# A change to a kernel

A Trainium2 kernel in Tile. Each change is traced through the code before it is run; then its result is given, and at the end why.

## The inputs

From the reference program:

~~~python
D_MODEL = 1024
BATCH = 1
SEQ = 2048
DEPTH = 2
N_A_LAYERS = DEPTH // 2
N_B_LAYERS = DEPTH - N_A_LAYERS
GLA_HEADS = 4
GLA_KEY_DIM = D_MODEL // 2
GLA_VAL_DIM = D_MODEL
GLA_HEAD_K = GLA_KEY_DIM // GLA_HEADS
GLA_HEAD_V = GLA_VAL_DIM // GLA_HEADS
GLA_GATE_RANK = 16
GLA_GATE_NORMALIZER = 16.0
GLA_CHUNK = 64
GLA_SPLITS = [GLA_KEY_DIM, 2 * GLA_KEY_DIM, 2 * GLA_KEY_DIM + GLA_VAL_DIM, 2 * GLA_KEY_DIM + 2 * GLA_VAL_DIM]
GLA_IN_DIM = 2 * GLA_KEY_DIM + 2 * GLA_VAL_DIM + GLA_GATE_RANK
SB_HEADS = 16
SB_HEAD_DIM = D_MODEL // SB_HEADS
SB_WIDTH = SB_HEADS * SB_HEAD_DIM
SB_QBLOCK = 128
RMS_EPS = 1e-6
kernel_name = 'yoco_gla_stickbreaking_adaln'
_first_inputs = setup_inputs
_narrow_inputs = setup_inputs
~~~

The reference program's inputs, by name, type and shape:

~~~text
x: float32 [1, 2048, 1024]
c: float32 [1, 1024]
norm_gain: float32 [2, 1024]
w_ada: float32 [2, 1024, 3072]
b_ada: float32 [2, 3072]
gla_w_in: float32 [1, 1024, 3088]
gla_w_gk2: float32 [1, 16, 512]
gla_b_gk: float32 [1, 512]
gla_o_gain: float32 [1, 256]
gla_w_out: float32 [1, 1024, 1024]
kv_gain: float32 [1024]
kv_w_ada: float32 [1024, 2048]
kv_b_ada: float32 [2048]
w_kv: float32 [1024, 2048]
sb_w_in: float32 [1, 1024, 2048]
sb_w_out: float32 [1, 1024, 1024]
final_gain: float32 [1024]
~~~

## The kernel

This version passes the check below. Lines that stand in the diff are not repeated here, as marked.

~~~python
from contextlib import ExitStack
import numpy as np
import concourse.bass as bass
import concourse.tile as tile
from concourse import mybir
from concourse._compat import with_exitstack
F32 = mybir.dt.float32
F32R = mybir.dt.float32r
AF = mybir.ActivationFunctionType
ALU = mybir.AluOpType
PSUM = bass.MemoryType.PSUM
DRAM = bass.MemoryType.DRAM
P = 128
D = 1024
KT = D // P
SEQ = 2048
TG = 512
NG = SEQ // TG
GH = 4
GV = 256
SBP = 8
EPS = 1e-6
GN = 16.0
QS = 128.0 ** -0.5
SCALE_B = 64.0 ** -0.5
@with_exitstack
# ... lines 27 to 41 stand in the diff
    def t4(name, shape, dt=F32):
        return m4.tile(shape, dt, tag="m4", name=name)
    def tact(name):
# ... lines 45 to 50 stand in the diff
                            fill=0.0, base=0, channel_multiplier=1)
    mean_d = cpool.tile([P, P], F32, tag="mean_d", name="mean_d")
    nc.vector.memset(mean_d, 1.0 / D)
    mean_v = cpool.tile([P, P], F32, tag="mean_v", name="mean_v")
    nc.vector.memset(mean_v, 1.0 / GV)
    ones = cpool.tile([P, 1], F32, tag="ones", name="ones")
    nc.vector.memset(ones, 1.0)
    epsc = cpool.tile([P, 1], F32, tag="epsc", name="epsc")
    nc.vector.memset(epsc, EPS)
    def vec(name, n):
        t = cpool.tile([P, n], F32, tag=name, name=f"v_{name}")
        nc.sync.dma_start(t, I[name])
        return t
    c_col = vec("c", KT)
    s_col = cpool.tile([P, KT], F32, tag="s_col", name="s_col")
    nc.scalar.activation(s_col, c_col, AF.Sigmoid)
    nc.vector.tensor_tensor(s_col, s_col, c_col, op=ALU.mult)
    b_ada = vec("b_ada", 48)
    norm_gain = vec("norm_gain", 16)
    kv_b_ada = vec("kv_b_ada", 16)
    kv_gain = vec("kv_gain", KT)
# ... lines 72 to 112 stand in the diff
        r = t2(f"r_{name}")
        q = t2(f"rq_{name}")
        nc.scalar.activation(r, ms, AF.Ln, bias=epsc)
        nc.scalar.activation(r, r, AF.Exp, scale=-0.5)
        nc.scalar.activation(q, r, AF.Square)
        nc.vector.scalar_tensor_tensor(q, ms, epsc, q, op0=ALU.add, op1=ALU.mult)
        nc.vector.tensor_scalar(q, q, -0.5, 1.5, op0=ALU.mult, op1=ALU.add)
        nc.vector.tensor_tensor(r, r, q, op=ALU.mult)
        return r
    def sumsq(name, xs):
        acc = t2(f"ss_{name}")
        for i, x in enumerate(xs):
            if i == 0:
                nc.scalar.activation(acc, x, AF.Square)
            else:
                s = t2(f"sq_{name}_{i}")
                nc.scalar.activation(s, x, AF.Square)
                nc.vector.tensor_tensor(acc, acc, s, op=ALU.add)
        return acc
    def split(dst, src):
        nc.scalar.activation(dst[:, 0], src, AF.Copy)
# ... lines 134 to 139 stand in the diff
                raw = wraw.tile([P, D], F32, tag="wraw", name=f"wa_{name}_{j}_{kt}")
                nc.sync.dma_start(raw, w[kt * P:(kt + 1) * P, (j0 + j) * D:(j0 + j + 1) * D])
                s = s_col[:, kt:kt + 1]
                if kt == 0:
# ... lines 144 to 155 stand in the diff
        return a, cond[:, 0:8]
# ... lines 157 to 163 stand in the diff
            t = t4(f"x_{g}_{i}", [P, 2, TG])
# ... lines 165 to 176 stand in the diff
            xn = t2(f"xn_{g}_{kt}")
            nc.vector.tensor_tensor(xn, xs[kt], r, op=ALU.mult)
            nc.scalar.activation(xn, xn, AF.Identity, bias=b[:, kt:kt + 1], scale=a[:, kt:kt + 1])
            split(h, xn)
            hs.append(h)
        return hs
    masks = t4("masks", [P, 2, TG])
    nc.gpsimd.memset(masks, 1.0)
    nc.gpsimd.memset(masks[:, 0].rearrange("p (c t) -> p c t", t=64)[:, :, 0:1], 0.0)
    nc.gpsimd.memset(masks[:, 1].rearrange("p (c t) -> p c t", t=128)[:, :, 0:1], 0.0)
    state = t4("state", [P, GH, GV])
    nc.gpsimd.memset(state, 0.0)
    lrw = cpool.tile([P, KT, 32], F32R, tag="lrw", name="lrw")
    gk2 = cpool.tile([32, 512], F32, tag="gk2", name="gk2")
    def gate_weights():
        raw = m2.tile([P, KT, 16], F32, tag="m2", name="lrw_raw")
        nc.sync.dma_start(raw, I["w_lr"])
        nc.scalar.activation(lrw[:, :, 0:16], raw, AF.Copy)
# ... lines 195 to 387 stand in the diff
        nc.vector.scalar_tensor_tensor(L.k[B, 0], pk[A], bk[A], L.k[A, 0].bitcast(F32),
# ... lines 389 to 499 stand in the diff
        for f in range(KT):
# ... lines 501 to 515 stand in the diff
def _blocks(w, n):
    w = np.asarray(w)
    return np.ascontiguousarray(w.reshape(KT, P, w.shape[1] // n, n).transpose(2, 1, 0, 3))
def _pair(a, b, n=P):
    return np.ascontiguousarray(np.concatenate([_blocks(a, n), _blocks(b, n)], axis=3))
def layout(inp):
    inp = {k: np.asarray(v) for k, v in inp.items()}
    wi = inp["gla_w_in"][0]
    kd = 512
    return {
        "x": np.ascontiguousarray(inp["x"][0].reshape(NG, TG, KT, P).transpose(0, 3, 2, 1)),
        "c": _col(inp["c"]),
        "b_ada": _col(inp["b_ada"]),
        "norm_gain": _col(inp["norm_gain"]),
        "kv_b_ada": _col(inp["kv_b_ada"]),
        "kv_gain": _col(inp["kv_gain"]),
        "final_gain": _col(inp["final_gain"]),
        "b_gk": _col(inp["gla_b_gk"]),
        "o_gain": _col(inp["gla_o_gain"]),
        "w_ada": inp["w_ada"],
        "kv_w_ada": inp["kv_w_ada"],
        "w_kq": _pair(wi[:, kd:2 * kd], wi[:, 0:kd]),
        "w_v": _blocks(wi[:, 2 * kd:2 * kd + D], 256),
        "w_g": _blocks(wi[:, 2 * kd + D:2 * kd + 2 * D], 256),
        "w_lr": _blocks(wi[:, 2 * kd + 2 * D:], 16)[0],
        "w_gk2": inp["gla_w_gk2"][0],
        "w_out0": _blocks(inp["gla_w_out"][0], 256),
        "w_kv": _pair(inp["w_kv"][:, :D], inp["w_kv"][:, D:]),
        "w_qg": _pair(inp["sb_w_in"][0][:, :D], inp["sb_w_in"][0][:, D:]),
        "w_out1": _blocks(inp["sb_w_out"][0], 256),
    }
def kernel(**inputs):
    import concourse.bacc as _bacc
    from concourse.bass_utils import run_bass_kernel_spmd as _run
    nc = _bacc.Bacc("TRN2", target_bir_lowering=False, num_devices=1)
    arrays, I = {}, {}
    for name, a in layout(inputs).items():
        arrays[f"in_{name}_dram"] = a = np.ascontiguousarray(a)
        I[name] = nc.dram_tensor(f"in_{name}_dram", a.shape, mybir.dt.from_np(a.dtype), kind="ExternalInput").ap()
    O = {"y": nc.dram_tensor("out_y_dram", (NG, P, KT, TG), F32, kind="ExternalOutput").ap()}
    with tile.TileContext(nc) as tc:
        yoco_kernel(tc, I, O)
    r = _run(nc, [arrays], core_ids=[0])
    y = r.results[0]["out_y_dram"]
    return np.ascontiguousarray(y.transpose(0, 3, 2, 1).reshape(1, SEQ, D))
~~~

## The check

Each version is built for the chip and then run in the instruction-level simulator with its race detector on. The run must end, and the outputs must be finite and agree with the reference within bounds. A version can fail by a data race, a semaphore race, a deadlock, NaN or inf, wrong values, a read of memory that it has not written, or a refusal by the build. The simulator fills memory that was never written with NaN and refuses most reads of bytes that still belong to an earlier tile. Tile gives a tile its slot at its first write; tiles of one tag take their slots in the order in which the code first writes them, while other ready work may be reordered; a deadlock over slots is found when the kernel is built.

## Change 1, to the kernel above

~~~diff
--- before.py
+++ after.py
@@ -27,15 +27,15 @@
 def yoco_kernel(ctx: ExitStack, tc: tile.TileContext, I: dict, O: dict):
     nc = tc.nc
     cpool = ctx.enter_context(tc.tile_pool(name="cpool", bufs=1))
-    act = ctx.enter_context(tc.tile_pool(name="act", bufs=14))
+    act = ctx.enter_context(tc.tile_pool(name="act", bufs=16))
     wraw = ctx.enter_context(tc.tile_pool(name="wraw", bufs=3))
     wsp = ctx.enter_context(tc.tile_pool(name="wsp", bufs=10))
     m4 = ctx.enter_context(tc.tile_pool(name="m4", bufs=12))
-    m2 = ctx.enter_context(tc.tile_pool(name="m2", bufs=20))
+    m2 = ctx.enter_context(tc.tile_pool(name="m2", bufs=18))
     pl = ctx.enter_context(tc.tile_pool(name="pl", bufs=2, space=PSUM))
-    pz = ctx.enter_context(tc.tile_pool(name="pz", bufs=3, space=PSUM))
+    pz = ctx.enter_context(tc.tile_pool(name="pz", bufs=2, space=PSUM))
     pw = ctx.enter_context(tc.tile_pool(name="pw", bufs=2, space=PSUM))
-    po = ctx.enter_context(tc.tile_pool(name="po", bufs=1, space=PSUM))
+    po = ctx.enter_context(tc.tile_pool(name="po", bufs=2, space=PSUM))
     dram = ctx.enter_context(tc.tile_pool(name="dram", bufs=1, space=DRAM))
     def t2(name, dt=F32):
         return m2.tile([P, TG], dt, tag="m2", name=name)
@@ -45,6 +45,7 @@
         return act.tile([P, 2, TG], F32R, tag="act", name=name)
     def bank(pool, name):
         return pool.tile([P, 512], F32, tag=pool.name, name=name)
+    ctx.enter_context(tc.manual_schedule(engines={mybir.EngineType.PE}))
     ident = cpool.tile([P, P], F32, tag="ident", name="ident")
     nc.gpsimd.memset(ident, 1.0)
     nc.gpsimd.affine_select(ident, ident, pattern=[[-1, P]], compare_op=ALU.is_equal,
@@ -72,41 +73,56 @@
     final_gain = vec("final_gain", KT)
     b_gk = vec("b_gk", GH)
     o_gain = vec("o_gain", 2)
-    def load_w(name, src, scale=None, bias_acc=None):
+    mods = {}
+    def load_half(name, src, hf):
+        raw = wraw.tile([P, 4, 256], F32, tag="wraw", name=f"wr_{name}_{hf}")
+        nc.sync.dma_start(raw, src[:, 4 * hf:4 * hf + 4, :])
+        hi = wsp.tile([P, 4, 256], F32R, tag="wsp", name=f"wh_{name}_{hf}")
+        lo = wsp.tile([P, 4, 256], F32R, tag="wsp", name=f"wl_{name}_{hf}")
+        return raw, hi, lo
+    def load_split(name, src):
         out = []
         for hf in range(2):
-            raw = wraw.tile([P, 4, 256], F32, tag="wraw", name=f"wr_{name}_{hf}")
-            nc.sync.dma_start(raw, src[:, 4 * hf:4 * hf + 4, :])
-            hi = wsp.tile([P, 4, 256], F32R, tag="wsp", name=f"wh_{name}_{hf}")
-            lo = wsp.tile([P, 4, 256], F32R, tag="wsp", name=f"wl_{name}_{hf}")
-            if scale is None:
-                nc.scalar.activation(hi, raw, AF.Copy)
-                nc.vector.tensor_tensor(lo, raw, hi.bitcast(F32), op=ALU.subtract)
-            else:
-                acc, shift = bias_acc
-                for j in range(4):
-                    kt = 4 * hf + j
-                    s = scale[:, kt:kt + 1]
-                    nc.scalar.activation(hi[:, j], raw[:, j], AF.Copy, scale=s)
-                    nc.vector.scalar_tensor_tensor(lo[:, j], raw[:, j], s, hi[:, j].bitcast(F32),
-                                                   op0=ALU.mult, op1=ALU.subtract)
-                    b = shift[:, kt:kt + 1]
-                    if kt == 0:
-                        nc.vector.tensor_scalar(acc, raw[:, j], b, None, op0=ALU.mult)
-                    else:
-                        nc.vector.scalar_tensor_tensor(acc, raw[:, j], b, acc,
-                                                       op0=ALU.mult, op1=ALU.add)
+            raw, hi, lo = load_half(name, src, hf)
+            nc.scalar.activation(hi, raw, AF.Copy)
+            nc.vector.tensor_tensor(lo, raw, hi.bitcast(F32), op=ALU.subtract)
+            out += [(hi[:, j], lo[:, j]) for j in range(4)]
+        return out
+    def load_scaled(name, src, out, mod, acc):
+        a, b = mod
+        for hf in range(2):
+            raw, hi, lo = load_half(name, src, hf)
+            out += [(hi[:, j], lo[:, j]) for j in range(4)]
             for j in range(4):
-                out.append((hi[:, j], lo[:, j]))
-        return out
-    def mm3(out, w, blk, x, n=KT):
-        for kt in range(n):
+                kt = 4 * hf + j
+                s = a[:, kt:kt + 1]
+                nc.scalar.activation(hi[:, j], raw[:, j], AF.Copy, scale=s)
+                nc.vector.scalar_tensor_tensor(lo[:, j], raw[:, j], s, hi[:, j].bitcast(F32),
+                                               op0=ALU.mult, op1=ALU.subtract)
+                s = b[:, kt:kt + 1]
+                if kt == 0:
+                    nc.vector.tensor_scalar(acc, raw[:, j], s, None, op0=ALU.mult)
+                else:
+                    nc.vector.scalar_tensor_tensor(acc, raw[:, j], s, acc, op0=ALU.mult, op1=ALU.add)
+                yield
+    def mm3(out, w, blk, x, order=range(KT), first=True, last=True):
+        end = len(order) - 1
+        for i, kt in enumerate(order):
             hi, lo = w[kt]
             hi = hi[:, blk * P:(blk + 1) * P]
             lo = lo[:, blk * P:(blk + 1) * P]
-            nc.tensor.matmul(out, hi, x[kt][:, 0], start=kt == 0, stop=False)
+            nc.tensor.matmul(out, hi, x[kt][:, 0], start=first and i == 0, stop=False)
             nc.tensor.matmul(out, hi, x[kt][:, 1], start=False, stop=False)
-            nc.tensor.matmul(out, lo, x[kt][:, 0], start=False, stop=kt == n - 1)
+            nc.tensor.matmul(out, lo, x[kt][:, 0], start=False, stop=last and i == end)
+            yield
+    def run(gen):
+        for _ in gen:
+            pass
+    def alongside(main, side, every=1):
+        for i, _ in enumerate(main):
+            if i % every == every - 1:
+                next(side, None)
+        run(side)
     def rstd(name, sq, mean):
         ms = bank(po, f"ms_{name}")
         nc.tensor.matmul(ms, mean, sq, start=True, stop=True)
@@ -134,6 +150,7 @@
         nc.vector.tensor_tensor(dst[:, 1], src, dst[:, 0].bitcast(F32), op=ALU.subtract)
     def ada(name, w, b, j0, n):
         cond = cpool.tile([P, 8 * n], F32, tag=f"cond_{name}", name=f"cond_{name}")
+        mods[name] = cond
         for j in range(n):
             acc = t4(f"aa_{name}_{j}", [P, D])
             for kt in range(KT):
@@ -144,12 +161,13 @@
                     nc.vector.tensor_scalar(acc, raw, s, None, op0=ALU.mult)
                 else:
                     nc.vector.scalar_tensor_tensor(acc, raw, s, acc, op0=ALU.mult, op1=ALU.add)
+                yield
             pc = bank(pl, f"pc_{name}_{j}")
             for f in range(8):
                 nc.tensor.matmul(pc[:, f:f + 1], acc[:, f * P:(f + 1) * P], ones, start=True, stop=True)
             nc.vector.tensor_tensor(cond[:, 8 * j:8 * j + 8], pc[:, 0:8],
                                     b[:, 8 * (j0 + j):8 * (j0 + j) + 8], op=ALU.add)
-        return cond
+            yield
     def modulation(name, gain, cond):
         a = cpool.tile([P, KT], F32, tag=f"a_{name}", name=f"a_{name}")
         nc.vector.scalar_tensor_tensor(a, cond[:, 8:16], 1.0, gain, op0=ALU.add, op1=ALU.mult)
@@ -157,7 +175,6 @@
     x1_d = [dram.tile([P, KT, TG], F32, tag=f"x1_{g}", name=f"x1_{g}") for g in range(NG)]
     xn_d = [dram.tile([P, KT, 2, TG], F32, tag=f"xn_{g}", name=f"xn_{g}") for g in range(NG)]
     og_d = [dram.tile([P, SBP, TG], F32, tag=f"og_{g}", name=f"og_{g}") for g in range(NG)]
-    mods = {}
     def load_x(g):
         xs = []
         for i in range(4):
@@ -165,12 +182,8 @@
             nc.sync.dma_start(t, I["x"][g][:, 2 * i:2 * i + 2, :])
             xs += [t[:, 0], t[:, 1]]
         return xs
-    def normed(g, xs):
-        r = rstd(f"x{g}", sumsq(f"x{g}", xs), mean_d)
-        if g == 0:
-            cond = ada("l0", I["w_ada"][0], b_ada, 0, 2)
-            mods["l0"] = modulation("l0", norm_gain[:, 0:8], cond)
-        a, b = mods["l0"]
+    def modulated(g, xs, r):
+        a, b = mods["l0m"]
         hs = []
         for kt in range(KT):
             h = tact(f"h_{g}_{kt}")
@@ -195,193 +208,273 @@
         nc.vector.tensor_tensor(lrw[:, :, 16:32], raw, lrw[:, :, 0:16].bitcast(F32), op=ALU.subtract)
         nc.sync.dma_start(gk2[0:16], I["w_gk2"])
         nc.sync.dma_start(gk2[16:32], I["w_gk2"])
-    def gla_gate(g, hs):
-        pr = bank(pl, f"plr_{g}")
+    def gate_low_rank(T):
+        pr = bank(po, f"plr_{T.g}")
         for kt in range(KT):
-            nc.tensor.matmul(pr[0:32], lrw[:, kt], hs[kt][:, 0], start=kt == 0, stop=False)
-            nc.tensor.matmul(pr[0:32], lrw[:, kt], hs[kt][:, 1], start=False, stop=kt == KT - 1)
-        lr = t2(f"lr_{g}")
-        nc.vector.tensor_copy(lr[0:32], pr[0:32])
-        return lr
-    def gla_head(g, h, hs, lr):
-        u = bank(pz, f"u_{g}_{h}")
-        nc.tensor.matmul(u, gk2[:, h * P:(h + 1) * P], lr[0:32], start=True, stop=True)
+            nc.tensor.matmul(pr[0:32], lrw[:, kt], T.hs[kt][:, 0], start=kt == 0, stop=False)
+            nc.tensor.matmul(pr[0:32], lrw[:, kt], T.hs[kt][:, 1], start=False, stop=kt == KT - 1)
+        T.lr = t2(f"lr_{T.g}")
+        nc.vector.tensor_copy(T.lr[0:32], pr[0:32])
+    def gate(T, h):
+        n = f"{T.g}_{h}"
+        u = bank(po, f"u_{n}")
+        nc.tensor.matmul(u, gk2[:, h * P:(h + 1) * P], T.lr[0:32], start=True, stop=True)
         bg = b_gk[:, h:h + 1]
-        gk = t2(f"gk_{g}_{h}")
-        e = t2(f"e_{g}_{h}")
+        gk = t2(f"gk_{n}")
+        e = t2(f"e_{n}")
         nc.vector.tensor_scalar(gk, u, bg, 0.0, op0=ALU.add, op1=ALU.min)
         nc.scalar.activation(e, u, AF.Abs, bias=bg)
         nc.scalar.activation(e, e, AF.Exp, scale=-1.0)
         nc.scalar.activation(e, e, AF.Ln, bias=1.0)
         nc.vector.tensor_tensor(gk, gk, e, op=ALU.subtract)
         b64 = e
-        b128 = t2(f"b128_{g}_{h}")
+        b128 = t2(f"b128_{n}")
         nc.vector.tensor_tensor_scan(b64, masks[:, 0], gk, 0.0, ALU.mult, ALU.add)
         nc.vector.tensor_tensor_scan(b128, masks[:, 1], gk, 0.0, ALU.mult, ALU.add)
         b64c = b64.rearrange("p (c t) -> p c t", t=64)
         b128c = b128.rearrange("p (c t) -> p c t", t=128)
-        wkq = load_w(f"kq{g}_{h}", I["w_kq"][h])
-        wv = load_w(f"v{g}_{h}", I["w_v"][h])
-        pk = bank(pl, f"pk_{g}_{h}")
-        mm3(pk, wkq, 0, hs)
-        bl = m2.tile([P, 8], F32, tag="bl", name=f"bl_{g}_{h}", bufs=2)
+        bl = m2.tile([P, 8], F32, tag="bl", name=f"bl_{n}", bufs=2)
         nc.vector.tensor_scalar(bl[:, 0:4], b128c[:, :, 127], 1.0 / GN, None, op0=ALU.mult)
         nc.vector.tensor_scalar(bl[:, 4:8], b64c[:, 0::2, 63], 1.0 / GN, None, op0=ALU.mult)
-        ke = gk
-        nc.scalar.activation(ke, b64, AF.Exp, scale=-1.0 / GN)
-        kf = t2(f"kf_{g}_{h}")
-        kn = t2(f"kn_{g}_{h}")
+        G = Piece()
+        G.ke, G.kf, G.kn, G.qe, G.qf = gk, t2(f"kf_{n}"), t2(f"kn_{n}"), b64, b128
+        nc.scalar.activation(G.ke, b64, AF.Exp, scale=-1.0 / GN)
         for s in range(4):
-            nc.scalar.activation(kf[:, s * P:(s + 1) * P], b128[:, s * P:(s + 1) * P], AF.Exp,
+            nc.scalar.activation(G.kf[:, s * P:(s + 1) * P], b128[:, s * P:(s + 1) * P], AF.Exp,
                                  bias=bl[:, s:s + 1], scale=-1.0 / GN)
-            nc.scalar.activation(kn[:, s * 64:(s + 1) * 64], b64c[:, 2 * s, :], AF.Exp,
+            nc.scalar.activation(G.kn[:, s * 64:(s + 1) * 64], b64c[:, 2 * s, :], AF.Exp,
                                  bias=bl[:, 4 + s:5 + s], scale=-1.0 / GN)
-        qe = b64
-        qf = b128
-        nc.scalar.activation(qe, b64, AF.Exp, scale=1.0 / GN)
-        nc.scalar.activation(qf, b128, AF.Exp, scale=1.0 / GN)
-        dec = m2.tile([P, 4], F32, tag="dec", name=f"dec_{g}_{h}", bufs=2)
-        nc.scalar.activation(dec, bl[:, 0:4], AF.Exp)
-        nc.vector.tensor_tensor(ke, pk, ke, op=ALU.mult)
-        nc.vector.tensor_tensor(kf, pk, kf, op=ALU.mult)
-        nc.vector.tensor_tensor(kn[:, 0:256].rearrange("p (c t) -> p c t", t=64),
-                                pk.rearrange("p (c t) -> p c t", t=64)[:, 0::2, :],
-                                kn[:, 0:256].rearrange("p (c t) -> p c t", t=64), op=ALU.mult)
-        pq = bank(pl, f"pq_{g}_{h}")
-        mm3(pq, wkq, 1, hs)
-        nc.vector.scalar_tensor_tensor(qe, pq, QS, qe, op0=ALU.mult, op1=ALU.mult)
-        nc.vector.scalar_tensor_tensor(qf, pq, QS, qf, op0=ALU.mult, op1=ALU.mult)
-        v = t4(f"v_{g}_{h}", [P, 4, GV])
+        nc.scalar.activation(G.qe, b64, AF.Exp, scale=1.0 / GN)
+        nc.scalar.activation(G.qf, b128, AF.Exp, scale=1.0 / GN)
+        G.dec = m2.tile([P, 4], F32, tag="dec", name=f"dec_{n}", bufs=3)
+        nc.scalar.activation(G.dec, bl[:, 0:4], AF.Exp)
+        T.G[h] = G
+    def qkv(T, h):
+        n = f"{T.g}_{h}"
+        G = T.G[h]
+        wv = load_split(f"v{n}", I["w_v"][h])
+        wkq = load_split(f"kq{n}", I["w_kq"][h])
+        G.v = t4(f"v_{n}", [P, 4, GV])
         for half in range(2):
-            pv = bank(pl, f"pv_{g}_{h}_{half}")
+            pv = bank(pl, f"pv_{n}_{half}")
             for s in range(2):
                 tb = 2 * half + s
                 o = pv[:, s * GV:(s + 1) * GV]
                 for kt in range(KT):
                     hi, lo = wv[kt]
-                    xh = hs[kt][:, 0, tb * P:(tb + 1) * P]
-                    xl = hs[kt][:, 1, tb * P:(tb + 1) * P]
+                    xh = T.hs[kt][:, 0, tb * P:(tb + 1) * P]
+                    xl = T.hs[kt][:, 1, tb * P:(tb + 1) * P]
                     nc.tensor.matmul(o, xh, hi, start=kt == 0, stop=False)
                     nc.tensor.matmul(o, xh, lo, start=False, stop=False)
                     nc.tensor.matmul(o, xl, hi, start=False, stop=kt == KT - 1)
-            nc.scalar.activation(v[:, 2 * half:2 * half + 2], pv, AF.Copy)
-        psc = bank(pw, f"psc_{g}_{h}")
+                    if kt % 2:
+                        yield
+            nc.scalar.activation(G.v[:, 2 * half:2 * half + 2], pv, AF.Copy)
+        pk = bank(pl, f"pk_{n}")
+        yield from mm3(pk, wkq, 0, T.hs)
+        nc.vector.tensor_tensor(G.ke, pk, G.ke, op=ALU.mult)
+        kn = G.kn[:, 0:256].rearrange("p (c t) -> p c t", t=64)
+        nc.vector.tensor_tensor(kn, pk.rearrange("p (c t) -> p c t", t=64)[:, 0::2, :], kn, op=ALU.mult)
+        nc.vector.tensor_tensor(G.kf, pk, G.kf, op=ALU.mult)
+        pq = bank(pl, f"pq_{n}")
+        yield from mm3(pq, wkq, 1, T.hs)
+        nc.vector.scalar_tensor_tensor(G.qe, pq, QS, G.qe, op0=ALU.mult, op1=ALU.mult)
+        nc.vector.scalar_tensor_tensor(G.qf, pq, QS, G.qf, op0=ALU.mult, op1=ALU.mult)
+    def gla(T, h):
+        n = f"{T.g}_{h}"
+        G = T.G.pop(h)
+        psc = bank(pw, f"psc_{n}")
         for s in range(4):
             c0 = s * P
-            nc.tensor.matmul(psc[:, c0:c0 + P], ke[:, c0:c0 + P], qe[:, c0:c0 + P], start=True, stop=True)
-            nc.tensor.matmul(psc[0:64, c0 + 64:c0 + P], kn[:, s * 64:(s + 1) * 64],
-                             qe[:, c0 + 64:c0 + P], start=True, stop=True)
-        sc = t2(f"sc_{g}_{h}")
+            nc.tensor.matmul(psc[:, c0:c0 + P], G.ke[:, c0:c0 + P], G.qe[:, c0:c0 + P], start=True, stop=True)
+            nc.tensor.matmul(psc[0:64, c0 + 64:c0 + P], G.kn[:, s * 64:(s + 1) * 64],
+                             G.qe[:, c0 + 64:c0 + P], start=True, stop=True)
+            yield
+        sc = t2(f"sc_{n}")
         nc.scalar.activation(sc, psc, AF.Copy)
         sc3 = sc.rearrange("p (c t) -> p c t", t=P)
         nc.gpsimd.affine_select(sc3, sc3, pattern=[[0, 4], [1, P]], compare_op=ALU.is_ge,
                                 fill=0.0, base=0, channel_multiplier=-1)
-        pkt = bank(pw, f"pkt_{g}_{h}")
+        pkt = bank(pw, f"pkt_{n}")
         for s in range(4):
-            nc.tensor.transpose(pkt[:, s * P:(s + 1) * P], kf[:, s * P:(s + 1) * P], ident)
-        kt_ = t2(f"kft_{g}_{h}")
-        nc.vector.tensor_copy(kt_, pkt)
-        pos = [bank(pz, f"po_{g}_{h}_{v2}") for v2 in range(2)]
+            nc.tensor.transpose(pkt[:, s * P:(s + 1) * P], G.kf[:, s * P:(s + 1) * P], ident)
+        kft = t2(f"kft_{n}")
+        nc.vector.tensor_copy(kft, pkt)
+        yield
+        yield
+        yield
+        pos = [bank(pz, f"po_{n}_{v2}") for v2 in range(2)]
         st = state[:, h]
         for s in range(4):
             for v2 in range(2):
                 o = pos[v2][:, s * P:(s + 1) * P]
-                nc.tensor.matmul(o, v[:, s, v2 * P:(v2 + 1) * P], sc[:, s * P:(s + 1) * P],
+                nc.tensor.matmul(o, G.v[:, s, v2 * P:(v2 + 1) * P], sc[:, s * P:(s + 1) * P],
                                  start=True, stop=False)
-                nc.tensor.matmul(o, st[:, v2 * P:(v2 + 1) * P], qf[:, s * P:(s + 1) * P],
+                nc.tensor.matmul(o, st[:, v2 * P:(v2 + 1) * P], G.qf[:, s * P:(s + 1) * P],
                                  start=False, stop=True)
-            pst = bank(pw, f"pst_{g}_{h}_{s}")
-            nc.tensor.matmul(pst[:, 0:GV], kt_[:, s * P:(s + 1) * P], v[:, s], start=True, stop=True)
-            nc.vector.scalar_tensor_tensor(st, st, dec[:, s:s + 1], pst[:, 0:GV],
+            pst = bank(pw, f"pst_{n}_{s}")
+            nc.tensor.matmul(pst[:, 0:GV], kft[:, s * P:(s + 1) * P], G.v[:, s], start=True, stop=True)
+            nc.vector.scalar_tensor_tensor(st, st, G.dec[:, s:s + 1], pst[:, 0:GV],
                                            op0=ALU.mult, op1=ALU.add)
-        r = rstd(f"o{g}_{h}", sumsq(f"o{g}_{h}", pos), mean_v)
-        on = t4(f"on_{g}_{h}", [P, 2, TG])
+            yield
+            yield
+        ss = sumsq(f"o{n}", pos)
+        yield
+        yield
+        yield
+        yield
+        r = rstd(f"o{n}", ss, mean_v)
+        on = t4(f"on_{n}", [P, 2, TG])
         for v2 in range(2):
             nc.vector.scalar_tensor_tensor(on[:, v2], pos[v2], o_gain[:, v2:v2 + 1], r,
                                            op0=ALU.mult, op1=ALU.mult)
-        return on
-    def gla_out_gate(g, h, hs, on):
-        wg = load_w(f"g{g}_{h}", I["w_g"][h])
-        ogs = []
+        T.on[h] = on
+        yield
+    def out_gate(T, h):
+        n = f"{T.g}_{h}"
+        wg = load_split(f"g{n}", I["w_g"][h])
         for v2 in range(2):
-            pg = bank(pl, f"pg_{g}_{h}_{v2}")
-            mm3(pg, wg, v2, hs)
-            sg = t2(f"sg_{g}_{h}_{v2}")
+            pg = bank(pl, f"pg_{n}_{v2}")
+            yield from mm3(pg, wg, v2, T.hs)
+            sg = t2(f"sg_{n}_{v2}")
             nc.scalar.activation(sg, pg, AF.Sigmoid)
             nc.vector.tensor_tensor(sg, pg, sg, op=ALU.mult)
+            T.sg[h, v2] = sg
+    def gated(T, h):
+        on = T.on.pop(h)
+        for v2 in range(2):
+            sg = T.sg.pop((h, v2))
             nc.vector.tensor_tensor(sg, on[:, v2], sg, op=ALU.mult)
-            og = tact(f"og_{g}_{h}_{v2}")
+            og = tact(f"og_{T.g}_{h}_{v2}")
             split(og, sg)
-            ogs.append(og)
-        return ogs
-    def gla_out(g, ogs):
-        if g == 0:
-            mods["g0"] = ada("g0", I["w_ada"][0], b_ada, 2, 1)
-        gate = mods["g0"]
-        x1s = []
+            T.og.append(og)
+    def out_proj(T):
+        g = T.g
+        gt = mods["g0"]
+        T.x1 = []
         for fp in range(4):
-            w = load_w(f"o{g}_{fp}", I["w_out0"][fp])
+            w = load_split(f"o{g}_{fp}", I["w_out0"][fp])
             x1 = t4(f"x1_{g}_{fp}", [P, 2, TG])
             nc.sync.dma_start(x1, I["x"][g][:, 2 * fp:2 * fp + 2, :])
             for j in range(2):
                 f = 2 * fp + j
                 py = bank(pl, f"py_{g}_{f}")
-                mm3(py, w, j, ogs)
-                nc.vector.scalar_tensor_tensor(x1[:, j], py, gate[:, f:f + 1], x1[:, j],
+                yield from mm3(py, w, j, T.og)
+                nc.vector.scalar_tensor_tensor(x1[:, j], py, gt[:, f:f + 1], x1[:, j],
                                                op0=ALU.mult, op1=ALU.add)
-                x1s.append(x1[:, j])
+                T.x1.append(x1[:, j])
             nc.sync.dma_start(x1_d[g][:, 2 * fp:2 * fp + 2, :], x1)
-        r = rstd(f"y{g}", sumsq(f"y{g}", x1s), mean_d)
+    def normed_out(T):
+        g = T.g
+        ss = sumsq(f"y{g}", T.x1)
+        for _ in range(16):
+            yield
+        r = rstd(f"y{g}", ss, mean_d)
         for f in range(KT):
-            nc.vector.tensor_tensor(x1s[f], x1s[f], r, op=ALU.mult)
+            nc.vector.tensor_tensor(T.x1[f], T.x1[f], r, op=ALU.mult)
             xn = tact(f"x1n_{g}_{f}")
-            split(xn, x1s[f])
+            split(xn, T.x1[f])
             nc.sync.dma_start(xn_d[g][:, f], xn.bitcast(F32))
-    def layer0():
-        hs = normed(0, load_x(0))
-        gate_weights()
-        for g in range(NG):
-            lr = gla_gate(g, hs)
-            ons = [gla_head(g, h, hs, lr) for h in range(GH)]
-            ogs = []
-            for h in range(GH):
-                ogs += gla_out_gate(g, h, hs, ons[h])
-            gla_out(g, ogs)
-            if g == 1:
-                cond = ada("kv", I["kv_w_ada"], kv_b_ada, 0, 2)
-                mods["kv"] = modulation("kv", kv_gain, cond)
-            if g == 2:
-                cond = ada("l1", I["w_ada"][1], b_ada[:, 24:48], 0, 3)
-                mods["l1"] = modulation("l1", norm_gain[:, 8:16], cond)
-                mods["g1"] = cond[:, 16:24]
-            if g + 1 < NG:
-                hs = normed(g + 1, load_x(g + 1))
+            yield
     class Piece:
         pass
-    def pair_weights(p):
+    def start_group(g):
+        T = Piece()
+        T.g, T.G, T.on, T.sg, T.og = g, {}, {}, {}, []
+        T.x = load_x(g)
+        T.ss = sumsq(f"x{g}", T.x)
+        return T
+    def chain(*gens):
+        for x in gens:
+            yield from x
+    def call(f, *a):
+        f(*a)
+        yield
+    def layer0():
+        T = start_group(0)
+        r = rstd("x0", T.ss, mean_d)
+        gate_weights()
+        run(ada("l0", I["w_ada"][0], b_ada, 0, 2))
+        mods["l0m"] = modulation("l0", norm_gain[:, 0:8], mods["l0"])
+        T.hs = modulated(0, T.x, r)
+        after = iter(())
+        slow = chain(ada("g0", I["w_ada"][0], b_ada, 2, 1))
+        for g in range(NG):
+            gate_low_rank(T)
+            gate(T, 0)
+            alongside(qkv(T, 0), chain(after, call(gate, T, 1)), 1)
+            for h in range(1, GH):
+                side = chain(gla(T, h - 1), call(gate, T, h + 1) if h + 1 < GH else ())
+                alongside(qkv(T, h), side, 1)
+                alongside(out_gate(T, h - 1), slow if g else chain(slow), 1 if g else 1)
+                gated(T, h - 1)
+            side = gla(T, GH - 1)
+            if g + 1 < NG:
+                N = start_group(g + 1)
+            alongside(out_gate(T, GH - 1), side, 1)
+            gated(T, GH - 1)
+            if g + 1 < NG:
+                r = rstd(f"x{g + 1}", N.ss, mean_d)
+                N.hs = modulated(g + 1, N.x, r)
+            run(out_proj(T))
+            after = normed_out(T)
+            if g == 0:
+                slow = ada("kv", I["kv_w_ada"], kv_b_ada, 0, 2)
+            if g == 1:
+                mods["kvm"] = modulation("kv", kv_gain, mods["kv"])
+                slow = ada("l1", I["w_ada"][1], b_ada[:, 24:48], 0, 3)
+            if g == 2:
+                mods["l1m"] = modulation("l1", norm_gain[:, 8:16], mods["l1"])
+                mods["g1"] = mods["l1"][:, 16:24]
+                slow = iter(())
+            if g + 1 < NG:
+                T = N
+        run(after)
+    A, B = slice(0, 64), slice(64, 128)
+    def new_weights(p):
         W = Piece()
-        accs = [m2.tile([P, 256], F32, tag="wacc", name=f"wacc_{p}_{i}", bufs=2) for i in range(2)]
-        W.kv = load_w(f"kv{p}", I["w_kv"][p], mods["kv"][0], (accs[0], mods["kv"][1]))
-        W.qg = load_w(f"qg{p}", I["w_qg"][p], mods["l1"][0], (accs[1], mods["l1"][1]))
-        pb = bank(pl, f"pb_{p}")
-        W.bias = m2.tile([P, 4], F32, tag="wbias", name=f"wbias_{p}", bufs=2)
-        for i in range(4):
-            nc.tensor.matmul(pb[:, i:i + 1], accs[i // 2][:, (i % 2) * P:(i % 2 + 1) * P], ones,
-                             start=True, stop=True)
-        nc.vector.tensor_copy(W.bias, pb[:, 0:4])
+        W.acc = t2(f"wacc_{p}").rearrange("p (i f) -> p i f", i=2)
+        W.w, W.bias = {}, [None, None]
         return W
-    def pair_linear(p, g, W, prev):
+    def pair_weights(p, W, i):
+        which, m = (("w_kv", "kvm"), ("w_qg", "l1m"))[i]
+        W.w[which] = []
+        return load_scaled(f"{which}{p}", I[which][p], W.w[which], mods[m], W.acc[:, i])
+    def pair_bias(p, W, i):
+        if W.bias[i] is None:
+            pb = bank(pl, f"pb_{p}_{i}")
+            W.bias[i] = m2.tile([P, 2], F32, tag="wbias", name=f"wbias_{p}_{i}", bufs=4)
+            for j in range(2):
+                nc.tensor.matmul(pb[:, j:j + 1], W.acc[:, i, j * P:(j + 1) * P], ones,
+                                 start=True, stop=True)
+            nc.vector.tensor_copy(W.bias[i], pb[:, 0:2])
+        return W.bias[i][:, 0:1], W.bias[i][:, 1:2]
+    LIN_STEPS = 4 * KT
+    def pair_linear(p, g, W, Ls):
         L = Piece()
+        prev = Ls[g - 1] if g else None
+        Ls.append(L)
         xs = []
         for kt in range(KT):
             x = tact(f"xb_{p}_{g}_{kt}")
             nc.sync.dma_start(x.bitcast(F32), xn_d[g][:, kt])
             xs.append(x)
         n = f"{p}_{g}"
-        bk, bv, bq, bgt = [W.bias[:, i:i + 1] for i in range(4)]
-        A, B = slice(0, 64), slice(64, 128)
+        pv = bank(pl, f"lv_{n}")
+        yield from mm3(pv, W.w["w_kv"], 1, xs)
+        bk, bv = pair_bias(p, W, 0)
+        vt = t2(f"vt_{n}")
+        nc.scalar.activation(vt, pv, AF.Identity, bias=bv)
+        L.last = m2.tile([P, 1], F32, tag="vlast", name=f"vl_{n}", bufs=2)
+        nc.gpsimd.tensor_copy(L.last, vt[:, TG - 1:TG])
+        dv = t2(f"dv_{n}")
+        nc.vector.tensor_tensor(dv[:, 1:], vt[:, 1:], vt[:, 0:TG - 1], op=ALU.subtract)
+        if prev is None:
+            nc.gpsimd.tensor_copy(dv[:, 0:1], vt[:, 0:1])
+        else:
+            nc.gpsimd.tensor_tensor(dv[:, 0:1], vt[:, 0:1], prev.last, op=ALU.subtract)
         pk = bank(pl, f"lk_{n}")
-        mm3(pk, W.kv, 0, xs)
+        yield from mm3(pk, W.w["w_kv"], 0, xs)
         L.k = t4(f"k_{n}", [P, 2, TG], F32R)
         nc.scalar.activation(L.k[A, 0], pk[A], AF.Identity, bias=bk[A])
         nc.scalar.activation(L.k[B, 1], pk[B], AF.Identity, bias=bk[B])
@@ -389,111 +482,118 @@
                                        op0=ALU.add, op1=ALU.subtract)
         nc.vector.scalar_tensor_tensor(L.k[A, 1], pk[B], bk[B], L.k[B, 1].bitcast(F32),
                                        op0=ALU.add, op1=ALU.subtract)
-        pv = bank(pl, f"lv_{n}")
-        mm3(pv, W.kv, 1, xs)
-        vt = m2.tile([P, TG + 1], F32, tag="vt", name=f"vt_{n}", bufs=2)
-        nc.scalar.activation(vt[:, 1:], pv, AF.Identity, bias=bv)
-        if prev is None:
-            nc.gpsimd.memset(vt[:, 0:1], 0.0)
-        else:
-            nc.gpsimd.tensor_copy(vt[:, 0:1], prev.vt[:, TG:TG + 1])
-        L.vt = vt
-        dv = t2(f"dv_{n}")
-        nc.vector.tensor_tensor(dv, vt[:, 1:], vt[:, 0:TG], op=ALU.subtract)
-        pd = bank(pl, f"pd_{n}")
-        for s in range(4):
-            nc.tensor.transpose(pd[:, s * P:(s + 1) * P], dv[:, s * P:(s + 1) * P], ident)
-        L.v = t4(f"v2_{n}", [P, 4, 2, 2, 64], F32R)
-        pd4 = pd.rearrange("p (s h d) -> p s h d", s=4, h=2)
-        nc.scalar.activation(L.v[:, :, :, 0], pd4, AF.Copy)
-        nc.vector.tensor_tensor(L.v[:, :, :, 1], pd4, L.v[:, :, :, 0].bitcast(F32), op=ALU.subtract)
         pq = bank(pl, f"lq_{n}")
-        mm3(pq, W.qg, 0, xs)
+        yield from mm3(pq, W.w["w_qg"], 0, xs)
+        bq, bgt = pair_bias(p, W, 1)
         L.q = t4(f"q_{n}", [P, 2, TG], F32R)
         L.ql = t2(f"ql_{n}", F32R)
         nc.scalar.activation(L.q[A, 0], pq[A], AF.Identity, bias=bq[A])
         nc.scalar.activation(L.q[B, 1], pq[B], AF.Identity, bias=bq[B])
-        nc.scalar.activation(L.q[B, 0], pq[A], AF.Identity, bias=bq[A])
-        nc.scalar.activation(L.q[A, 1], pq[B], AF.Identity, bias=bq[B])
+        nc.gpsimd.dma_start(L.q[B, 0].bitcast(F32), L.q[A, 0].bitcast(F32))
+        nc.gpsimd.dma_start(L.q[A, 1].bitcast(F32), L.q[B, 1].bitcast(F32))
         nc.vector.scalar_tensor_tensor(L.ql[A], pq[A], bq[A], L.q[A, 0].bitcast(F32),
                                        op0=ALU.add, op1=ALU.subtract)
         nc.vector.scalar_tensor_tensor(L.ql[B], pq[B], bq[B], L.q[B, 1].bitcast(F32),
                                        op0=ALU.add, op1=ALU.subtract)
         pg = bank(pl, f"lg_{n}")
-        mm3(pg, W.qg, 1, xs)
+        for i, _ in enumerate(mm3(pg, W.w["w_qg"], 1, xs)):
+            yield
+            if i == 5:
+                pd = bank(pl, f"pd_{n}")
+                for s in range(4):
+                    nc.tensor.transpose(pd[:, s * P:(s + 1) * P], dv[:, s * P:(s + 1) * P], ident)
+                L.v = t4(f"v2_{n}", [P, 4, 2, 2, 64], F32R)
+                pd4 = pd.rearrange("p (s h d) -> p s h d", s=4, h=2)
+                nc.scalar.activation(L.v[:, :, :, 0], pd4, AF.Copy)
+                nc.vector.tensor_tensor(L.v[:, :, :, 1], pd4, L.v[:, :, :, 0].bitcast(F32), op=ALU.subtract)
         L.g = t2(f"g_{n}")
         nc.scalar.activation(L.g, pg, AF.Sigmoid, bias=bgt)
         nc.vector.scalar_tensor_tensor(L.g, pg, bgt, L.g, op0=ALU.add, op1=ALU.mult)
-        return L
-    def attention(p, g, Ls):
-        L = Ls[g]
-        og = t2(f"oB_{p}_{g}")
-        for h in range(2):
+    class Unit:
+        def __init__(self, p, g, h, c, Ls, before):
+            self.p, self.g, self.h, self.c = p, g, h, c
+            self.Ls, self.before = Ls, before
+            self.diag = c == g
+            self.n = f"{p}_{g}_{h}_{c}"
+            self.S, self.split = [], []
+        def scores(self, tb):
+            L, h, diag = self.Ls[self.g], self.h, self.diag
+            k = self.Ls[self.c].k
+            mine = slice(64 * h, 64 * h + 64)
+            w = (tb + 1) * P if diag else TG
+            tcol = slice(tb * P, (tb + 1) * P)
+            z = bank(pz, f"z_{self.n}_{tb}")[:, 0:w]
+            nc.tensor.matmul(z, L.q[:, h, tcol], k[:, h, 0:w], start=True, stop=False)
+            nc.tensor.matmul(z, L.ql[mine, tcol], k[mine, h, 0:w], start=False, stop=True)
+            s_ = t2(f"S_{self.n}_{tb}")
+            s = s_[:, 0:w]
+            nc.scalar.activation(s, z, AF.Sigmoid, scale=SCALE_B)
+            nc.scalar.activation(z, z, AF.Sigmoid, scale=-SCALE_B)
+            if diag:
+                nc.gpsimd.affine_select(s[:, w - P:], s[:, w - P:], pattern=[[-1, P]],
+                                        compare_op=ALU.is_gt, fill=0.0, base=0, channel_multiplier=1)
+            nc.vector.tensor_tensor_scan(s[:, ::-1], z[:, ::-1], s[:, ::-1],
+                                         0.0 if diag else self.before.S[tb][:, 0:1], ALU.mult, ALU.add)
+            self.S.append(s_)
+        def turn(self, sb):
+            t0 = sb if self.diag else 0
+            pt = bank(pw, f"pt_{self.n}_{sb}")
+            for tb in range(t0, 4):
+                nc.tensor.transpose(pt[:, tb * P:(tb + 1) * P], self.S[tb][:, sb * P:(sb + 1) * P], ident)
+            hi = t2(f"sh_{self.n}_{sb}", F32R)[:, t0 * P:]
+            lo = t2(f"sl_{self.n}_{sb}", F32R)[:, t0 * P:]
+            nc.scalar.activation(hi, pt[:, t0 * P:], AF.Copy)
+            nc.vector.tensor_tensor(lo, pt[:, t0 * P:], hi.bitcast(F32), op=ALU.subtract)
+            self.split.append((hi, lo))
+        def values(self, sb):
+            if self.diag and sb == 0:
+                self.o = bank(po, f"o_{self.n}")
+            elif sb == 0:
+                self.o = self.before.o
+            t0 = sb if self.diag else 0
+            o = self.o[:, t0 * P:]
+            v = self.Ls[self.c].v[:, sb, self.h].rearrange("p a d -> p (a d)")
+            hi, lo = self.split[sb]
+            nc.tensor.matmul(o, v, hi, start=self.diag and sb == 0, stop=False)
+            nc.tensor.matmul(o, v, lo, start=False, stop=self.c == 0 and sb == 3)
+            if self.c == 0 and sb == 3:
+                self.finish()
+        def finish(self):
+            p, g, h = self.p, self.g, self.h
+            L = self.Ls[g]
             mine = slice(64 * h, 64 * h + 64)
             other = slice(64 - 64 * h, 128 - 64 * h)
-            po_ = bank(po, f"o_{p}_{g}_{h}")
-            prev = None
-            for c in range(g, -1, -1):
-                n = f"{p}_{g}_{h}_{c}"
-                diag = c == g
-                S = []
-                for tb in range(4):
-                    w = (tb + 1) * P if diag else TG
-                    tcol = slice(tb * P, (tb + 1) * P)
-                    z = bank(pz, f"z_{n}_{tb}")
-                    nc.tensor.matmul(z[:, 0:w], L.q[:, h, tcol], Ls[c].k[:, h, 0:w], start=True, stop=False)
-                    nc.tensor.matmul(z[:, 0:w], L.ql[mine, tcol], Ls[c].k[mine, h, 0:w], start=False, stop=True)
-                    s = t2(f"S_{n}_{tb}")
-                    nc.scalar.activation(s[:, 0:w], z[:, 0:w], AF.Sigmoid, scale=SCALE_B)
-                    nc.scalar.activation(z[:, 0:w], z[:, 0:w], AF.Sigmoid, scale=-SCALE_B)
-                    if diag:
-                        nc.gpsimd.affine_select(s[:, w - P:w], s[:, w - P:w], pattern=[[-1, P]],
-                                                compare_op=ALU.is_gt, fill=0.0, base=0,
-                                                channel_multiplier=1)
-                    nc.vector.tensor_tensor_scan(s[:, 0:w][:, ::-1], z[:, 0:w][:, ::-1], s[:, 0:w][:, ::-1],
-                                                 0.0 if diag else prev[tb][:, 0:1], ALU.mult, ALU.add)
-                    S.append(s)
-                prev = S
-                for sb in range(4):
-                    t0 = sb if diag else 0
-                    w0 = t0 * P
-                    pt = bank(pw, f"pt_{n}_{sb}")
-                    for tb in range(t0, 4):
-                        nc.tensor.transpose(pt[:, tb * P:(tb + 1) * P], S[tb][:, sb * P:(sb + 1) * P], ident)
-                    hi = t2(f"sh_{n}_{sb}", F32R)
-                    lo = t2(f"sl_{n}_{sb}", F32R)
-                    nc.scalar.activation(hi[:, w0:], pt[:, w0:], AF.Copy)
-                    nc.vector.tensor_tensor(lo[:, w0:], pt[:, w0:], hi[:, w0:].bitcast(F32), op=ALU.subtract)
-                    vv = Ls[c].v[:, sb, h].rearrange("p a d -> p (a d)")
-                    first = diag and sb == 0
-                    last = c == 0 and sb == 3
-                    nc.tensor.matmul(po_[:, w0:], vv, hi[:, w0:], start=first, stop=False)
-                    nc.tensor.matmul(po_[:, w0:], vv, lo[:, w0:], start=False, stop=last)
+            if h == 0:
+                L.o = t2(f"oB_{p}_{g}")
             tmp = t2(f"ot_{p}_{g}_{h}")
-            nc.scalar.activation(tmp[mine], po_[other], AF.Copy)
-            nc.vector.tensor_tensor(og[mine], po_[mine], tmp[mine], op=ALU.add)
-        nc.vector.tensor_tensor(og, og, L.g, op=ALU.mult)
-        nc.sync.dma_start(og_d[g][:, p], og)
+            nc.scalar.activation(tmp[mine], self.o[other], AF.Copy)
+            nc.vector.tensor_tensor(L.o[mine], self.o[mine], tmp[mine], op=ALU.add)
+            if h == 1:
+                nc.vector.tensor_tensor(L.o, L.o, L.g, op=ALU.mult)
+                nc.sync.dma_start(og_d[g][:, p], L.o)
+    FINAL_STEPS = 64
     def final(g):
-        gate = mods["g1"]
+        gt = mods["g1"]
         ogs = []
-        for i in range(4):
-            raw = t4(f"ogr_{g}_{i}", [P, 2, TG])
-            nc.sync.dma_start(raw, og_d[g][:, 2 * i:2 * i + 2, :])
-            for j in range(2):
-                og = tact(f"ogs_{g}_{i}_{j}")
-                split(og, raw[:, j])
-                ogs.append(og)
+        for i in range(SBP):
+            raw = t2(f"ogr_{g}_{i}")
+            nc.sync.dma_start(raw, og_d[g][:, i, :])
+            og = tact(f"ogs_{g}_{i}")
+            split(og, raw)
+            ogs.append(og)
         x2s = []
         for fp in range(4):
-            w = load_w(f"f{g}_{fp}", I["w_out1"][fp])
-            x2 = t4(f"x2_{g}_{fp}", [P, 2, TG])
+            w = load_split(f"f{g}_{fp}", I["w_out1"][fp])
+            x2 = act.tile([P, 2, TG], F32, tag="act", name=f"x2_{g}_{fp}")
             nc.sync.dma_start(x2, x1_d[g][:, 2 * fp:2 * fp + 2, :])
+            pys = [bank(pl, f"pf_{g}_{2 * fp + j}") for j in range(2)]
+            for hf in range(2):
+                for j in range(2):
+                    yield from mm3(pys[j], w, j, ogs, range(4 * hf, 4 * hf + 4), hf == 0, hf == 1)
             for j in range(2):
                 f = 2 * fp + j
-                py = bank(pl, f"pf_{g}_{f}")
-                mm3(py, w, j, ogs)
-                nc.vector.scalar_tensor_tensor(x2[:, j], py, gate[:, f:f + 1], x2[:, j],
+                py = pys[j]
+                nc.vector.scalar_tensor_tensor(x2[:, j], py, gt[:, f:f + 1], x2[:, j],
                                                op0=ALU.mult, op1=ALU.add)
                 x2s.append(x2[:, j])
         r = rstd(f"f{g}", sumsq(f"f{g}", x2s), mean_d)
@@ -501,15 +601,70 @@
             nc.vector.scalar_tensor_tensor(x2s[f], x2s[f], final_gain[:, f:f + 1], r,
                                            op0=ALU.mult, op1=ALU.mult)
             nc.sync.dma_start(O["y"][g][:, f, :], x2s[f])
+    LAG_T, LAG_V = 4 + 1, 1
+    def layer1():
+        Ls = {p: [] for p in range(SBP)}
+        Ws = {0: new_weights(0)}
+        for i in range(2):
+            run(pair_weights(0, Ws[0], i))
+        run(pair_linear(0, 0, Ws[0], Ls[0]))
+        turns, values = [], []
+        def step(gens, at):
+            for f in gens:
+                gen, n, f0, f1 = f[:4]
+                want = min(n, int(n * (at - f0) / (f1 - f0) + 1e-6))
+                while f[4] < want:
+                    next(gen, None)
+                    f[4] += 1
+        for p in range(SBP):
+            for g in range(NG):
+                units = []
+                for h in range(2):
+                    before = None
+                    for c in range(g, -1, -1):
+                        before = Unit(p, g, h, c, Ls[p], before)
+                        units.append(before)
+                fill = []
+                if g + 1 < NG:
+                    fill.append([pair_linear(p, g + 1, Ws[p], Ls[p]), LIN_STEPS, 0, 1, 0])
+                elif p + 1 < SBP:
+                    fill.append([pair_weights(p + 1, Ws[p + 1], 1), KT, 0, 0.4, 0])
+                    fill.append([pair_linear(p + 1, 0, Ws[p + 1], Ls[p + 1]), LIN_STEPS, 0, 1, 0])
+                if g == 2 and p + 1 < SBP:
+                    Ws[p + 1] = new_weights(p + 1)
+                    fill.append([pair_weights(p + 1, Ws[p + 1], 0), KT, 0.5, 1, 0])
+                if p == SBP - 1 and g:
+                    at = (LAG_T + LAG_V + 2) / (4 * len(units))
+                    if g + 1 < NG:
+                        at = max(at, 0.35)
+                        fill[0][3] = at
+                    fill.append([final(g - 1), FINAL_STEPS, at, 1, 0])
+                steps = [(u, j) for u in units for j in range(4)]
+                for i, (u, j) in enumerate(steps):
+                    u.scores(j)
+                    turns.append((u, j))
+                    step(fill, (i + 0.5) / len(steps))
+                    if len(values) > LAG_V:
+                        v = values.pop(0)
+                        v[0].values(v[1])
+                    step(fill, (i + 1) / len(steps))
+                    if len(turns) > LAG_T:
+                        t = turns.pop(0)
+                        t[0].turn(t[1])
+                        values.append(t)
+                for f in fill:
+                    run(f[0])
+        while turns or values:
+            if turns:
+                t = turns.pop(0)
+                t[0].turn(t[1])
+                values.append(t)
+            if len(values) > (LAG_V if turns else 0):
+                v = values.pop(0)
+                v[0].values(v[1])
+        run(final(NG - 1))
     layer0()
-    for p in range(SBP):
-        W = pair_weights(p)
-        Ls = []
-        for g in range(NG):
-            Ls.append(pair_linear(p, g, W, Ls[-1] if Ls else None))
-            attention(p, g, Ls)
-            if p == SBP - 1:
-                final(g)
+    layer1()
 def _col(a):
     a = np.asarray(a).reshape(-1)
     return np.ascontiguousarray(a.reshape(-1, P).T)
~~~

### Trace

1. The hunks, in order.
- Pools: `act` 14→16, `m2` 20→18, `pz` 3→2, `po` 1→2. `manual_schedule` is set for PE.
- `load_w` splits into `load_split` and the generator `load_scaled`; `mm3` yields per kt. `run` and `alongside` are new.
- `ada` becomes a generator that stores `mods[name]`; `normed` becomes `modulated`.
- Layer 0 is rebuilt as `gate`, `qkv`, `gla`, `out_gate`, `gated`, `out_proj`, `normed_out`.
- Layer 1: weights and bias by halves, `pair_linear` as a generator, two q quadrants filled by DMA, `Unit`, `final` as a generator with `pys` in `pl`, and `layer1` with its `step` schedule.

2. Space. Per partition: `act` 65536, `wraw` 12288, `wsp` 40960, `m4` 49152, `m2` 36864, together 204800 B. `cpool` holds 1536 for three squares, 3072 for `lrw` and `gk2`, and about 930 for the small ones. The small m2 tags padded to 32 B add 352. The total is near 210700 B against about 212,800. PSUM banks: 2+2+2+2 = 8. Both fit.

3. Layer 0 names. Is `mods["g0"]` written before `out_proj(0)`? `slow` is `ada("g0")`; `alongside` ends with `run(side)`, so it finishes in the h=1 `out_gate`. "kv" finishes in g=1 and "l1" in g=2, each before its `modulation`. `mods["l0m"]` is set before `modulated`. Every read has its writer.

4. Layer 0 slots. `act`: after the last `out_gate` T.hs is free, leaving 8 og plus 8 N.hs = 16 of 16. Then `x1n` replaces og. `m2`: lr, two G of 5, `sc` and `kft` make 13; sumsq and rstd tiles come as G tiles leave. `m4`: masks, state, 4 x, v, on, plus one `aa` at most, so 9 of 12. `pz`: two `pos`, `bufs=2`, read before the next head's. `pl`: one `pg` and one `pc`. None exceeds its pool.

5. Interleaved accumulation. Could two groups in one bank clear each other's bits? The Trainium skill's PSUM page says that, of two groups open at once in the same bank and quadrant, the second `first_mm` clears the first group's bits. Each `mm3` output has its own tile and thus its own bank. In `pv` the second column half starts after the first has ended. In `psc` each matmul is a complete group. In `final`, `first=hf == 0` clears only on the first half and `pys[0]`, `pys[1]` are separate banks. This closes.

6. New operands. `L.q[B, 0]` is filled from `L.q[A, 0]` by a GpSimd DMA, SBUF to SBUF, both viewed as F32, so no cast. It runs after the activation by tile dependencies. The first column of `dv` is a Pool op in SBUF; `prev.last` is written by the previous group's `tensor_copy`. `W.acc` is a 512-float tile cut in two. No engine meets a forbidden memory.

7. `wsp` in layer 1. At g=2 the new kv weights begin at 0.5 of the steps; eight old tiles plus 2 make 10. By 0.5 `pair_linear` has had 16 nexts, which ends `pv` and `pk`, so the old kv tiles leave before the second half comes. It fits.

8. `m2` in layer 1, g=2, i=20. S tiles: 1+4+1 = 6; two sh/sl pairs: 4; `L.g`, `L.ql`, `L.o`, `acc`, `dv`, new `ql`: 6. That makes 16 against 18. Would a wait there lock? The z matmul does not need the S slot, so PE goes on to `values(13)`, whose two matmuls free sh and sl. The S write would only wait a little. This would be a stall, not a cycle.

9. `m4` in layer 1: at g=3, four k, four v, one q, plus the next pair's k, q, v, is 12 of 12. The tiles for the group after that come only when old ones have gone.

10. `pl` in layer 1. `pair_linear` yields 8 times in each of pv, pk, pq, pg, 32 in all, and `LIN_STEPS = 4 * KT` = 32. The 32nd `next` stops at the yield for i=7 of the pg loop. The lines after it, `nc.scalar.activation(L.g, pg, AF.Sigmoid, bias=bgt)` and the multiply, run only at `run(f[0])`, after all score steps. For that time the bank `lg_{n}` stays live. Does anything else ask for `pl` then? For p<7 nothing does: `pair_weights` uses no bank.

11. Take p=7, g=1. Units: 4, steps: 16. `at = (5 + 1 + 2) / 16` = 0.5, and `fill[0][3] = at`. At i=7, second call, at=0.5: linear wants 32, final wants 0. `lg_7_2` holds one `pl` slot; `pd_7_2` has been read and is free.
At i=8, first call, 0.53125: final wants int(64·0.03125/0.5) = 4. These are kt 0..3 into `pys[0]`, which takes the second slot. At i=8, second call, 0.5625: final wants 8. The fifth `next` is j=1, the first write of `pys[1]`, a third live bank with `bufs=2`.

12. Can one of the two leave? `pys[0]` needs its hf=1 matmuls, which follow `pys[1]`'s in PE order, and PE is manually scheduled, so they cannot pass. `lg_7_2` needs the sigmoid and the multiply. ACT and DVE work may be reordered, so could the sigmoid move ahead? Its output `L.g` is a tile of tag m2, and its first write in code order comes after those of the S tiles for i=9..15. S for i=9 reads `z`, whose matmul stands behind `pys[1]`'s on PE. Tiles of one tag are first written in code order, so `L.g` waits for S(9), S(9) waits for PE, PE waits for a `pl` slot, and that slot waits for `L.g`. The cycle is closed.

13. Other branches. At p=7, g=2 the same shape returns, with `lg_7_3`. At g=3 no `pair_linear` stands beside `final(2)`, so two `pys` fit. `po` at the rstd in `final` holds one `o` plus `ms`, two of two.

14. Weighing. Names, space, accumulation groups and the other tags close. The `pl` cycle at p=7, g=1 rests on fixed PE order and the m2 write order, and appears while the schedule is built, before any run. A slot deadlock is forecast. The doubt is whether the builder lets the `L.g` write come earlier than its place.

Verdict before the run: it deadlocks (chance of passing: 17 in 100).

### Result

The version deadlocked.

~~~text
DeadlockException: Deadlock detected!
Tile wh_f0_0_1_23603 (needed by I-23605, InstActivation from kernel.py::87) is waiting for a slot of tag 'wsp' of pool 'wsp' (bufs=10); all of that tag's slots are held by wh_f0_0_0_23597, wh_w_kv7_0_21898, wh_w_kv7_1_22060, wh_w_qg7_0_22233, wh_w_qg7_1_22382, wl_f0_0_0_23598, wl_w_kv7_0_21899, wl_w_kv7_1_22061, wl_w_qg7_0_22234, wl_w_qg7_1_22383.
Tile wr_f0_2_0_23799 (needed by I-23800, InstDMACopy from kernel.py::79) is waiting for a slot of tag 'wraw' of pool 'wraw' (bufs=3); all of that tag's slots are held by wr_f0_0_1_23601, wr_f0_1_0_23696, wr_f0_1_1_23702.
Tile pf_0_1_23610 (needed by I-23625, InstMatmult from kernel.py::114) is waiting for a slot of tag 'pl' of pool 'pl' (bufs=2); all of that tag's slots are held by lg_7_2_23482, pf_0_0_23609.
Tile xb_7_3_4_24066 (needed by I-24067, InstDMACopy from kernel.py::460) is waiting for a slot of tag 'act' of pool 'act' (bufs=16); all of that tag's slots are held by ogs_0_0_23557, ogs_0_1_23562, ogs_0_2_23567, ogs_0_3_23572, ogs_0_4_23577, ogs_0_5_23582, ogs_0_6_23587, ogs_0_7_23592, x2_0_0_23607, x2_0_1_23708, x2_0_2_23811, x2_0_3_23913, xb_7_3_0_24058, xb_7_3_1_24060, xb_7_3_2_24062, xb_7_3_3_24064.
If the tiles on a line above must be live at the same time, raise bufs= for their tag or give some of them another tag.
  line 711, in kernel: with tile.TileContext(nc) as tc:
~~~

## Trying a fix

Steps 10 to 12 found it: `pf_0_1` waits for tag `pl`, bufs=2, held by `lg_7_2` and `pf_0_0`. The other waits follow from it. The repair emits the `L.g` reads within the 32 counted steps; a conditional yield keeps every other step's place.

~~~diff
--- before.py
+++ after.py
@@ -498,5 +498,6 @@
         pg = bank(pl, f"lg_{n}")
         for i, _ in enumerate(mm3(pg, W.w["w_qg"], 1, xs)):
-            yield
+            if i < KT - 1:
+                yield
             if i == 5:
                 pd = bank(pl, f"pd_{n}")
~~~

The 32nd `next` now runs through the sigmoid and multiply, before `final` starts at g=1 and g=2, so both `pys` get banks. Of `wsp`, eight pair tiles plus one half of `f0` make 10, and the half leaves after `pys[1]` has used it. The new risk is `L.g` held earlier in `m2`: nine S, two pairs and up to five others give 18 of 18. Tight, but it should pass. Chance of passing: 82 in 100.

The patched version passed the check.

The run confirms that dropping the last yield, so that the 32nd `next` runs the tail too, clears the build's deadlock; the patched version was not run on a chip. It cures the fault and keeps every counted step. It gives up only the later place of the `L.g` code, now traced ahead of the last turn of a group, and at p=7 already at i=7 of 16 in g=1 and at i=8 of 24 in g=2. `layer1` could instead finish `pair_linear` before `final` starts. The pass does not prove the `m2` count of 18.

## Why change 1 failed

A bank leaves only after its last reader, and tiles of one tag take their slots in the order of their first writes in the code. Both rules come from the check's text and from how tiles are released. Before the change `pair_linear` was a plain call that had written `L.g` before `attention` and `final` began, and PE had no fixed order.

On a chip. The build stops while the instructions are being ordered, so no program exists and nothing reaches a chip.

The trace in hindsight. Steps 10 to 12 decided it, and they hold. The message lists no full `m2`, which agrees with step 12: `L.g` is held by write order, not by lack of a slot. That link rests on the slot rule, not on a printed line. Step 12 could also have named the `sh` and `sl` tiles of the turn at i=8, which come before S(9).

Step 13's second place, g=2, was not reached by the failing build; the patched version empties that bank first too. The `wsp`, `wraw` and `act` lines were not forecast; they are waits behind the same jam. Step 8's `m2` has no line in the message, and the patched version, with `L.g` traced earlier, shows no lock there either.

To carry over. When a generator is advanced by a fixed step count, count its yields: work after the last yield needs one more `next`, or a last yield that stands behind that work. Check which bank stays live until then, and whether another generator started meanwhile needs the same tag.
